# A change to a kernel

A Trainium2 kernel in raw Bass. Each change is traced through the code before it is run; then its result is given, and at the end why.

## The inputs

From the reference program:

~~~python
D_MODEL = 1024
BATCH = 1
SEQ = 1024
DEPTH = 1
DEC_BATCH = 8
DEC_SEQ = 1
PAST_LEN = 2048
PAGE_SIZE = 128
HEAD_DIM = 64
N_HEADS_SB = 8
SB_WIDTH = N_HEADS_SB * HEAD_DIM
SB_BLOCK = 128
SB_BIAS_INIT = -6.0
DIL_CONFIGS = ((128, 1), (512, 4), (2048, 16))
N_DIL_GROUPS = len(DIL_CONFIGS)
HEADS_PER_GROUP = 4
DIL_GROUP_WIDTH = HEADS_PER_GROUP * HEAD_DIM
DIL_WIDTH = N_DIL_GROUPS * DIL_GROUP_WIDTH
IN_SPLITS = (SB_WIDTH,) * 3 + (DIL_WIDTH,) * 3 + (D_MODEL,) * 2
IN_WIDTH = sum(IN_SPLITS)
ROPE_THETA = 10000.0
RMS_EPS = 1e-6
N_EXPERTS = 64
N_EXPERT_GROUPS = 8
TOPK_GROUPS = 4
TOP_K = 8
D_EXPERT = 256
D_SHARED = 256
ROUTED_SCALE = 2.5
MOE_BLOCK_PROMPT = 128
MOE_BLOCK_SAMPLE = 8
kernel_name = 'hybrid_stickbreak_dilated_moe_step'
F32 = jnp.float32
_drawn_inputs = setup_inputs
def setup_inputs(seed: int = 0) -> dict:
    key = jax.random.key(seed)
    ks = iter(jax.random.split(key, 32))
    def nrm(shape, scale=1.0):
        return jax.random.normal(next(ks), shape, jnp.float32) * scale
    def gain(shape):
        return 1.0 + nrm(shape, 0.02)
    n_pages = PAST_LEN // PAGE_SIZE
    n_used = DEC_BATCH * n_pages
    n_pool = n_used + max(1, n_used // 4)
    inp = {}
    inp['x_prompt'] = nrm((BATCH, SEQ, D_MODEL))
    inp['x_sample'] = nrm((DEC_BATCH, DEC_SEQ, D_MODEL))
    inp['cache_sb_kv'] = nrm((DEPTH, n_pool, PAGE_SIZE, 2, N_HEADS_SB, HEAD_DIM))
    inp['page_table'] = jax.random.permutation(next(ks), n_pool)[:n_used].reshape(DEC_BATCH, n_pages).astype(jnp.int32)
    for g, (win, _) in enumerate(DIL_CONFIGS):
        inp['cache_win%d_kv' % g] = nrm((DEPTH, DEC_BATCH, min(win, PAST_LEN), 2, HEADS_PER_GROUP, HEAD_DIM))
    inp['norm1_g'] = gain((DEPTH, D_MODEL))
    inp['w_in'] = nrm((DEPTH, D_MODEL, IN_WIDTH), D_MODEL ** -0.5)
    inp['qn_g'] = gain((DEPTH, HEAD_DIM))
    inp['kn_g'] = gain((DEPTH, HEAD_DIM))
    inp['sb_bias'] = SB_BIAS_INIT + nrm((DEPTH, N_HEADS_SB), 0.1)
    inp['w_br_a'] = nrm((DEPTH, SB_WIDTH, D_MODEL), SB_WIDTH ** -0.5)
    inp['w_br_b'] = nrm((DEPTH, DIL_GROUP_WIDTH, D_MODEL), DIL_GROUP_WIDTH ** -0.5)
    inp['w_out'] = nrm((DEPTH, D_MODEL, D_MODEL), D_MODEL ** -0.5)
    inp['norm2_g'] = gain((DEPTH, D_MODEL))
    inp['w_router'] = nrm((DEPTH, D_MODEL, N_EXPERTS), D_MODEL ** -0.5)
    inp['router_bias'] = nrm((DEPTH, N_EXPERTS), 0.01)
    inp['w_e_gate'] = nrm((DEPTH, N_EXPERTS, D_MODEL, D_EXPERT), D_MODEL ** -0.5)
    inp['w_e_up'] = nrm((DEPTH, N_EXPERTS, D_MODEL, D_EXPERT), D_MODEL ** -0.5)
    inp['w_e_down'] = nrm((DEPTH, N_EXPERTS, D_EXPERT, D_MODEL), D_EXPERT ** -0.5)
    inp['w_s_gate'] = nrm((DEPTH, D_MODEL, D_SHARED), D_MODEL ** -0.5)
    inp['w_s_up'] = nrm((DEPTH, D_MODEL, D_SHARED), D_MODEL ** -0.5)
    inp['w_s_down'] = nrm((DEPTH, D_SHARED, D_MODEL), D_SHARED ** -0.5)
    return inp
def setup_inputs(seed=0):
    import zlib
    import numpy as np
    out = dict(_drawn_inputs(seed))
    spreads = {}
    factors = {'qn_g': 3.554, 'kn_g': 3.178}
    for name, (base, spread) in spreads.items():
        noise = np.random.default_rng([zlib.crc32(name.encode()), seed]).standard_normal(out[name].shape)
        drawn = base * np.exp(spread * noise) if base else spread * noise
        out[name] = __import__('jax').numpy.asarray(drawn.astype(out[name].dtype))
    for name, factor in factors.items():
        out[name] = (out[name] * factor).astype(out[name].dtype)
    return out
~~~

## The kernel

This version passes the check below. Parts that the changes do not touch are left out, as marked.

~~~python
import math
from contextlib import ExitStack
import numpy as np
import concourse.bass as bass
from concourse import mybir
ALU = mybir.AluOpType
ACT = mybir.ActivationFunctionType
F32 = mybir.dt.float32
F32R = mybir.dt.float32r
I32 = mybir.dt.int32
AX_X = mybir.AxisListType.X
P = 128
D = 1024
S = 1024
NS = 8
T = S + NS
NT = S // P + 1
PAST = 2048
PAGE = 128
NPAGES = PAST // PAGE
HD = 64
SBH = 8
SBW = SBH * HD
# ... lines 24 to 26 left out
GH = 4
# ... lines 28 to 38 left out
NBLK = -(-((T * TOPK + E * (BLK - 1)) // BLK) // TURN) * TURN
SLOTS = NBLK * BLK
WHOLE = 4
SURE = T * TOPK // BLK // WHOLE * WHOLE
# ... lines 43 to 55 left out
def build(nc, a, o):
# ... lines 57 to 61 left out
    scratch = dict(
        ht=dram("ht_scratch", [P, KC * T]),
        samp=dram("samp_scratch", [NS, 3 * SBW + 3 * DW]),
        dv=dram("dv_scratch", [S, DW]),
        znew=dram("znew_scratch", [NS, NG * GH]),
        mde=dram("mde_scratch", [NS * NG * GH, 3]),
        od=dram("od_scratch", [NG, T, GW + 2 * GH]),
        x1=dram("x1_scratch", [T, D]),
        x2=dram("x2_scratch", [T, D]),
        h2=dram("h2_scratch", [T + 1, D]),
# ... lines 72 to 75 left out
    with ExitStack() as ctx:
# ... lines 77 to 89 left out
        with ExitStack() as attention:
            turned = attention.enter_context(nc.sbuf_tensor("turned", [P, 20, S], F32))
            phase_project(nc, a, o, scratch, ident, turned)
            oT = attention.enter_context(nc.sbuf_tensor("oT", [P, SBH // 2, T], F32))
            odT = attention.enter_context(nc.sbuf_tensor("odT", [P, GW // P, T], F32))
            phase_sample_window(nc, a, o, scratch, ident)
            phase_prompt_window(nc, a, o, scratch, ident, turned, odT)
            phase_stick(nc, a, o, scratch, turned, oT)
            nc.clear_and_free_semaphores(held)
            nc.all_engine_barrier()
            phase_gate(nc, a, o, scratch, turned, oT, odT)
# ... lines 101 to 105 left out
def phase_project(nc, a, o, sc, ident, turned):
# ... lines 107 to 113 left out
    with ExitStack() as ctx:
# ... lines 115 to 124 left out
        hT = sb("hT", [P, KC, T])
# ... lines 126 to 161 left out
        def stores(i):
# ... lines 163 to 170 left out
            if n >= 3:
                for half in range(items[i]["w"] // GW):
# ... lines 173 to 180 left out
                    w0 = r0 - (S - min(WIN[g], S))
# ... lines 182 to 186 left out
        with nc.Block() as block:
# ... lines 188 to 292 left out
            def _(dve):
# ... lines 294 to 308 left out
                    dve.scalar_tensor_tensor(h[:m, t % 2, :], xin[:m, t % 2, :], r, gain[:m, :], ALU.mult, ALU.mult).then_inc(h_ready, 1)
                for i in range(NI):
                    if not items[i]["normed"]:
                        continue
                    n, t = items[i]["n"], items[i]["t"]
                    m = rows_of(t)
                    x = stage[:m, i % NSTAGE, :]
                    xh = x.rearrange("p (h d) -> p h d", d=HD)
                    dve.wait_ge(sqr_ready, n_normed[i + 1])
                    dve.tensor_reduce(hss[:m, :], sqr[:m, :].rearrange("p (h d) -> p h d", d=HD), AX_X, ALU.add).then_inc(sqr_used, 1)
                    dve.wait_ge(hrms_ready, n_normed[i + 1])
                    chain(dve.reciprocal(hrs[:m, :], hrms[:m, :]))
                    chain(dve.tensor_tensor(xh, xh, hrs[:m, :].unsqueeze(2).broadcast_to([m, 8, HD]), ALU.mult))
                    chain(dve.tensor_tensor(x, x, qkgain[:m, n - 3, :], ALU.mult))
                    x4 = x.rearrange("p (h a d) -> p h a d", a=2, d=32)
                    A = ropeA[:m, :].rearrange("p (h a d) -> p h a d", a=2, d=32)
                    B = ropeB[:m, :].rearrange("p (h a d) -> p h a d", a=2, d=32)
                    c3 = cos[:m, t, :].unsqueeze(1).broadcast_to([m, 16, 32])
                    s3 = sin[:m, t, :].unsqueeze(1).broadcast_to([m, 8, 32])
                    dve.tensor_tensor(ropeA[:m, :].rearrange("p (h d) -> p h d", d=32), x.rearrange("p (h d) -> p h d", d=32), c3, ALU.mult)
                    dve.tensor_tensor(B[:, :, 0, :], x4[:, :, 1, :], s3, ALU.mult)
                    chain(dve.tensor_tensor(B[:, :, 1, :], x4[:, :, 0, :], s3, ALU.mult))
                    dve.tensor_tensor(x4[:, :, 0, :], A[:, :, 0, :], B[:, :, 0, :], ALU.subtract)
                    dve.tensor_tensor(x4[:, :, 1, :], A[:, :, 1, :], B[:, :, 1, :], ALU.add).then_inc(normed, 1)
            @block.tensor
            def _(pe):
                pe.wait_ge(consts_in, 28 * 16)
                for t in range(NT):
                    m = rows_of(t)
                    pe.wait_ge(h_ready, t + 1)
                    if t >= 2:
                        pe.wait_ge(hT_copied, t - 1)
                    hv = h[:m, t % 2, :].rearrange("p (q c) -> p c q", c=KC)
                    for c in range(KC):
                        last = pe.transpose(pT[:, 2 * (t % 2) + c // 4, (c % 4) * P:(c % 4) * P + m], hv[:, c, :], ident[:m, :m])
                    last.then_inc(hT_psum, 1)
                pe.wait_ge(hT_copied, NT)
                for i in range(NI + 2):
                    if i < NI:
                        n, t, w = items[i]["n"], items[i]["t"], items[i]["w"]
                        m = rows_of(t)
                        if t == 0:
                            pe.wait_ge(w_loaded[n % 2], 16 * (n // 2 + 1))
                        if i >= 4:
                            pe.wait_ge(stage_ready, i - 3)
                        for c in range(KC):
                            last = pe.matmul(pP[:m, i % 4, :w], hT[:, c, t * P:t * P + m], wbuf[:, n % 2, c, :w],
                                             start=(c == 0), stop=(c == KC - 1))
                        last.then_inc(p_ready, 1)
                    j = i - 2
                    if j >= 0 and items[j]["turned"]:
                        if items[j]["normed"]:
                            pe.wait_ge(normed, n_normed[j + 1])
                        else:
                            pe.wait_ge(stage_ready, j + 1)
                        if n_turned[j] >= 4:
                            pe.wait_ge(turn_copied, n_turned[j] - 3)
                        for c in range(4):
                            last = pe.transpose(pT[:, n_turned[j] % 4, c * P:(c + 1) * P],
                                                stage[:, j % NSTAGE, c * P:(c + 1) * P], ident[:, :])
                        last.then_inc(turn_psum, 1)
def phase_stick(nc, a, o, sc, turned, oT):
    QC = 512
    R = 2
    RZ = 3
    items = []
    for hp in range(SBH // 2):
        for c in range(S // QC):
            top = (c + 1) * QC // P - 1
            for kb in range(top, -1, -1):
                off = max(0, kb * P - c * QC)
                items.append(dict(hp=hp, c=c, kb=kb, off=off, first=kb == top, last=kb == 0, diag=kb * P >= c * QC,
                                  prev=min(QC, off + P) if kb * P >= c * QC else 0))
    NI = len(items)
    n_diag = [sum(x["diag"] for x in items[:i]) for i in range(NI + 1)]
    GP = 4
    NPC = NPAGES // GP
    NKB, NVB = 4, 5
    V_LAG = 7
    L = 5
# ... lines 389 to 395 stand in the diff
        return s if rest == 0 and 0 <= s < NS else None
    pool_kv = a["cache_sb_kv"][0].rearrange("n p a h d -> n p a (h d)")
    n_pool = pool_kv.shape[0]
    with ExitStack() as ctx:
        sb = lambda name, shape, dt=F32: ctx.enter_context(nc.sbuf_tensor(name, shape, dt))
        sem = sc["semaphore"]
        v = sb("v_rows", [P, S // P, SBW])
        bias = sb("bias", [P, SBH])
        ntri = sb("ntri", [P, P])
        nones = sb("nones", [P, P])
        before = sb("before", [P, P])
        low = sb("low", [P, R, 2, QC])
        soft = sb("soft", [P, R, 2, QC])
        later = sb("later", [P, 2, 2, QC])
        prob = sb("prob", [P, R, 2, QC])
        spare = turned[:, 8:, :].rearrange("p a b -> p (a b)")
        K1, Q1 = NKB * GP * SBW, (NKB * GP + 2) * SBW
        kbuf = spare[:, :K1].rearrange("p (n j d) -> p n j d", n=NKB, j=GP)
        q = spare[:, K1:Q1].rearrange("p (n d) -> p n d", n=2)
        prod = spare[:, Q1:Q1 + GP * SBW].rearrange("p (j d) -> p j d", j=GP)
        vbuf = sb("vbuf", [P, NVB, GP, SBW])
        pages = sb("pages", [1, NS * NPAGES], I32)
        s_z = sb("s_z", [P, 2, NPAGES, SBH])
        s_low = sb("s_low", [P, NPAGES, SBH])
        s_soft = sb("s_soft", [P, 2, NPAGES, SBH])
        s_logit = sb("s_logit", [P, NPAGES, SBH])
        s_prob = sb("s_prob", [P, 2, NPAGES, SBH])
        pZ = ctx.enter_context(nc.psum_tensor("pZ", [P, RZ, 2, QC], F32))
# ... lines 424 to 430 stand in the diff
        low_ready = sem("p_low_ready")
        exp_ready = sem("p_exp_ready")
        ln_ready = sem("p_ln_ready")
        soft_ready = sem("p_soft_ready")
        soft_masked = sem("p_soft_masked")
        later_ready = sem("p_later_ready")
        sums_ready = sem("p_sums_ready")
        prob_ready = sem("p_prob_ready")
        prob_masked = sem("p_prob_masked")
        pv_done = sem("p_pv_done")
        out_copied = sem("p_out_copied")
        pages_in = sem("s_pages_in")
        q_in = [sem(f"s_q_in{i}") for i in range(2)]
        k_in = [sem(f"s_k_in{i}") for i in range(NKB)]
        vs_in = [sem(f"s_v_in{i}") for i in range(NVB)]
        s_prod_ready = sem("s_prod_ready")
        s_score_ready = sem("s_score_ready")
        s_z_ready = sem("s_z_ready")
        s_low_ready = sem("s_low_ready")
        s_exp_ready = sem("s_exp_ready")
        s_ln_ready = sem("s_ln_ready")
        s_soft_ready = sem("s_soft_ready")
        s_sums_ready = sem("s_sums_ready")
        s_logit_ready = sem("s_logit_ready")
        s_prob_ready = sem("s_prob_ready")
        s_v_used = sem("s_v_used")
        s_out_copied = sem("s_out_copied")
        with nc.Block() as block:
            @block.sync
            def _(sp):
                sp.dma_start(pages[:, :], a["page_table"].rearrange("s (n a) -> a (s n)", a=1)).then_inc(pages_in, 16)
                sp.dma_start(bias[:, :], a["sb_bias"].broadcast_to([P, SBH])).then_inc(consts_in, 16)
                sp.dma_start(ntri[:, :], a["ntri"]).then_inc(consts_in, 16)
                sp.dma_start(nones[:, :], a["nones"]).then_inc(consts_in, 16)
                sp.dma_start(before[:, :], a["before"]).then_inc(consts_in, 16)
                sp.dma_start(v[:, :, :], o[2][0, 0, :, 1].rearrange("(t p) h d -> p t (h d)", p=P)).then_inc(v_in, 16)
                sp.wait_ge(pages_in, 16)
                for n in range(NS * NPC + V_LAG):
                    if n < NS * NPC:
                        s, c = divmod(n, NPC)
                        if c == 0:
                            if s >= 2:
                                sp.wait_ge(s_prod_ready, NPC * (s - 1))
                            sp.dma_start(q[:, s % 2, :], sc["samp"][s:s + 1, 0:SBW].broadcast_to([P, SBW])).then_inc(q_in[s % 2], 16)
                        if n >= NKB:
                            sp.wait_ge(s_prod_ready, n - NKB + 1)
                        for j in range(GP):
                            pg = sp.value_load(pages[0:1, n * GP + j:n * GP + j + 1], min_val=0, max_val=n_pool - 1)
                            sp.dma_start(kbuf[:, n % NKB, j, :], pool_kv[bass.ds(pg, 1), :, 0, :].rearrange("n p d -> (n p) d")).then_inc(k_in[n % NKB], 16)
                    m = n - V_LAG
                    if m >= 0:
                        if m >= NVB:
                            sp.wait_ge(s_v_used, m - NVB + 1)
                        for j in range(GP):
                            pg = sp.value_load(pages[0:1, m * GP + j:m * GP + j + 1], min_val=0, max_val=n_pool - 1)
                            sp.dma_start(vbuf[:, m % NVB, j, :], pool_kv[bass.ds(pg, 1), :, 1, :].rearrange("n p d -> (n p) d")).then_inc(vs_in[m % NVB], 16)
            @block.vector
            def _(dve):
                dve.wait_ge(consts_in, 64)
                for i in range(-1, TICKS):
                    j = i - 1
                    if 0 <= j < NI:
                        off, h = items[j]["off"], 2 * items[j]["hp"]
                        dve.wait_ge(ln_ready, j + 1)
                        if j >= R:
                            dve.wait_ge(sums_ready, j - R + 1)
                            dve.wait_ge(later_ready, j - R + 1)
                        for par in range(2):
                            last = dve.scalar_tensor_tensor(soft[:, j % R, par, off:], pZ[:, j % RZ, par, off:], bias[:, h + par:h + par + 1],
                                                            low[:, j % R, par, off:], ALU.add, ALU.max)
                        last.then_inc(soft_ready, 1)
                    j = i - 3
                    if 0 <= j < NI and items[j]["last"]:
                        it = items[j]
                        dve.wait_ge(pv_done, j + 1)
                        dve.tensor_copy(oT[:, it["hp"], it["c"] * QC:(it["c"] + 1) * QC], pO[:, :]).then_inc(out_copied, 1)
                    for c in range(NPC):
                        s = at(i, PRODUCT[c])
                        if s is not None:
                            n = s * NPC + c
                            if c == 0:
                                dve.wait_ge(q_in[s % 2], 16 * (s // 2 + 1))
                            dve.wait_ge(k_in[n % NKB], 16 * GP * (n // NKB + 1))
                            if n:
                                dve.wait_ge(s_score_ready, n)
                            dve.tensor_tensor(prod[:, :, :], kbuf[:, n % NKB], q[:, s % 2, :].unsqueeze(1).broadcast_to([P, GP, SBW]),
                                              ALU.mult).then_inc(s_prod_ready, 1)
                        s = at(i, SCORE[c])
                        if s is not None:
                            n = s * NPC + c
                            dve.wait_ge(s_prod_ready, n + 1)
                            if s >= 2:
                                dve.wait_ge(s_logit_ready, s - 1)
                            dve.tensor_reduce(s_z[:, s % 2, c * GP:(c + 1) * GP, :].rearrange("p a h -> p (a h)"),
                                              prod[:, :, :].rearrange("p a (h d) -> p (a h) d", d=HD), AX_X, ALU.add).then_inc(s_score_ready, 1)
                    s = at(i, LOW)
                    if s is not None:
                        z = s_z[:, s % 2, :, :]
                        dve.wait_ge(s_score_ready, NPC * (s + 1))
                        dve.tensor_tensor(z, z, bias[:, :].unsqueeze(1).broadcast_to([P, NPAGES, SBH]), ALU.add).then_inc(s_z_ready, 1)
                        dve.wait_ge(s_z_ready, s + 1)
                        if s:
                            dve.wait_ge(s_soft_ready, s)
                        dve.tensor_scalar(s_low[:, :, :], z, 30.0, None, ALU.min).then_inc(s_low_ready, 1)
                    s = at(i, SOFT)
                    if s is not None:
                        dve.wait_ge(s_ln_ready, s + 1)
                        if s >= 2:
                            dve.wait_ge(s_sums_ready, s - 1)
                        dve.tensor_tensor(s_soft[:, s % 2, :, :], s_low[:, :, :], s_z[:, s % 2, :, :], ALU.max).then_inc(s_soft_ready, 1)
                    s = at(i, LOGIT)
                    if s is not None:
                        dve.wait_ge(s_sums_ready, s + 1)
                        if s:
                            dve.wait_ge(s_prob_ready, s)
                        dve.tensor_tensor(s_logit[:, :, :], s_sums.rearrange("p (a h) -> p a h", h=SBH), s_z[:, s % 2, :, :],
                                          ALU.add).then_inc(s_logit_ready, 1)
                    j = i + 1
                    if j < NI:
                        off, h = items[j]["off"], 2 * items[j]["hp"]
                        dve.wait_ge(z_ready, j + 1)
                        if j >= R:
                            dve.wait_ge(soft_ready, j - R + 1)
                        for par in range(2):
                            last = dve.tensor_scalar(low[:, j % R, par, off:], pZ[:, j % RZ, par, off:], bias[:, h + par:h + par + 1], 30.0,
# ... lines 556 to 564 stand in the diff
                for i in range(NI + 1):
                    if i < NI:
                        it = items[i]
                        off, prev = it["off"], it["prev"]
                        pool.wait_ge(soft_ready, i + 1)
                        if it["diag"]:
                            d = soft[:, i % R, :, off:off + P]
                            pool.tensor_tensor(d, d, before[:, :].unsqueeze(1).broadcast_to([P, 2, P]), ALU.mult).then_inc(soft_masked, 1)
                            pool.wait_ge(soft_masked, n_diag[i + 1])
                        kk = it["kb"] % 2
                        dst, old, s_ = later[:, kk], later[:, 1 - kk], soft[:, i % R]
                        if i:
                            pool.wait_ge(sums_ready, i)
                        last = None
                        if prev > off:
                            last = pool.tensor_copy(dst[:, :, off:prev], s_[:, :, off:prev])
                        if prev < QC:
                            pool.wait_ge(later_ready, i)
                            last = pool.tensor_tensor(dst[:, :, prev:], old[:, :, prev:], s_[:, :, prev:], ALU.add)
                        last.then_inc(later_ready, 1)
                    j = i - 1
                    if j >= 0 and items[j]["diag"]:
                        pool.wait_ge(prob_ready, j + 1)
                        d = prob[:, j % R, :, items[j]["off"]:items[j]["off"] + P]
                        pool.tensor_tensor(d, d, before[:, :].unsqueeze(1).broadcast_to([P, 2, P]), ALU.mult).then_inc(prob_masked, 1)
            @block.scalar
            def _(act):
                act.wait_ge(consts_in, 64)
                for i in range(-1, TICKS):
                    if 0 <= i < NI:
                        off = items[i]["off"]
                        act.wait_ge(low_ready, i + 1)
                        act.activation(low[:, i % R, :, off:], low[:, i % R, :, off:], ACT.Exp).then_inc(exp_ready, 1)
                    j = i - 2
                    if 0 <= j < NI:
                        off, h = items[j]["off"], 2 * items[j]["hp"]
                        act.wait_ge(sums_ready, j + 1)
                        if j >= R:
                            act.wait_ge(pv_done, j - R + 1)
                        for par in range(2):
                            last = act.activation(prob[:, j % R, par, off:], pZ[:, j % RZ, par, off:], ACT.Exp, bias=bias[:, h + par:h + par + 1])
                        last.then_inc(prob_ready, 1)
                    s = at(i, PROB)
                    if s is not None:
                        act.wait_ge(s_logit_ready, s + 1)
                        if s >= 2:
                            act.wait_ge(s_v_used, NPC * (s - 1))
                        act.activation(s_prob[:, s % 2, :, :], s_logit[:, :, :], ACT.Exp).then_inc(s_prob_ready, 1)
                    s = at(i, LN)
                    if s is not None:
                        act.wait_ge(s_low_ready, s + 1)
                        act.activation(s_low[:, :, :], s_low[:, :, :], ACT.Exp).then_inc(s_exp_ready, 1)
                    if 0 <= i < NI:
                        off = items[i]["off"]
                        act.wait_ge(exp_ready, i + 1)
                        act.activation(low[:, i % R, :, off:], low[:, i % R, :, off:], ACT.Ln, bias=1.0).then_inc(ln_ready, 1)
                    if s is not None:
                        act.wait_ge(s_exp_ready, s + 1)
                        act.activation(s_low[:, :, :], s_low[:, :, :], ACT.Ln, bias=1.0).then_inc(s_ln_ready, 1)
            @block.tensor
            def _(pe):
                pe.wait_ge(consts_in, 64)
                pe.wait_ge(v_in, 16)
                for i in range(-1, TICKS):
                    j = i - 3
                    if 0 <= j < NI:
                        it = items[j]
                        off = it["off"]
                        pe.wait_ge(prob_ready, j + 1)
                        if it["diag"]:
                            pe.wait_ge(prob_masked, n_diag[j + 1])
                        n = it["hp"] * (S // QC) + it["c"]
                        if it["first"] and n:
                            pe.wait_ge(out_copied, n)
                        for par in range(2):
                            last = pe.matmul(pO[64 * par:64 * par + 64, off:], v[:, it["kb"], (2 * it["hp"] + par) * HD:(2 * it["hp"] + par + 1) * HD],
                                             prob[:, j % R, par, off:], start=it["first"], stop=it["last"], skip_group_check=True)
                        last.then_inc(pv_done, 1)
                    j = i - 1
                    if 0 <= j < NI:
                        it = items[j]
                        off, prev = it["off"], it["prev"]
                        pe.wait_ge(soft_ready, j + 1)
                        if it["diag"]:
                            pe.wait_ge(soft_masked, n_diag[j + 1])
                        for par in range(2):
                            last = pe.matmul(pZ[:, j % RZ, par, off:], ntri[:, :], soft[:, j % R, par, off:], start=False, stop=True, skip_group_check=True)
                        if not it["first"] and prev < QC:
                            pe.wait_ge(later_ready, j)
                            for par in range(2):
                                last = pe.matmul(pZ[:, j % RZ, par, prev:], nones[:, :], later[:, 1 - it["kb"] % 2, par, prev:],
                                                 start=False, stop=True, skip_group_check=True)
                        last.then_inc(sums_ready, 1)
                    j = i + 1
                    if j < NI:
                        it = items[j]
                        if j >= RZ:
                            pe.wait_ge(prob_ready, j - RZ + 1)
                        for par in range(2):
                            b = 64 * par
                            last = pe.matmul(pZ[:, j % RZ, par, it["off"]:], turned[b:b + 64, 4 + it["hp"], it["kb"] * P:(it["kb"] + 1) * P],
# ... lines 666 to 671 stand in the diff
                        if s:
                            pe.wait_ge(s_logit_ready, s)
                        pe.matmul(s_sums, ntri[:, :], s_soft[:, s % 2, :, :].rearrange("p a h -> p (a h)"), start=True, stop=True,
                                  skip_group_check=True)
                        for p in range(1, NPAGES):
                            last = pe.matmul(s_sums[:, :p * SBH].rearrange("p (a h) -> p a h", h=SBH), nones[:, :],
# ... lines 678 to 698 stand in the diff
    Q0, K0, V0 = 3 * SBW, 3 * SBW + DW, 3 * SBW + 2 * DW
    with ExitStack() as ctx:
        sb = lambda name, shape, dt=F32: ctx.enter_context(nc.sbuf_tensor(name, shape, dt))
        sem = sc["semaphore"]
        kv = sb("kv_win", [P, NS, NG, 2 * GW])
        q = sb("q_win", [P, NS, DW])
        new = sb("new_rows", [NS, 3 * DW])
        prod = sb("prod_win", [P, 2, GW])
        prodn = sb("prod_new", [NS, DW])
        z = sb("z_win", [P, NR])
        znew = sb("z_new", [NS, NG * GH])
        zt = sb("z_turned", [NR, P + 1])
        mde = sb("mde", [NR, 3])
        nmax = sb("nmax", [NR, 1])
        mden = sb("mden", [NS, NG * GH, 3])
        em = sb("em", [P, NS, NG * GH, NS])
        vnew = sb("v_new_part", [NS, NG, GW])
        packed = sb("packed_win", [NS, NG, GW + 2 * GH])
        pA = ctx.enter_context(nc.psum_tensor("pA_win", [P, 512], F32))
        pB = ctx.enter_context(nc.psum_tensor("pB_win", [P, 512], F32))
        pV = ctx.enter_context(nc.psum_tensor("pV_win", [P, 2, 512], F32))
        q_in = sem("w_q_in")
        new_in = sem("w_new_in")
        kv_in = [sem(f"w_kv_in{g}") for g in range(NG)]
        prod_ready = sem("w_prod_ready")
        z_ready = sem("w_z_ready")
        step = sem("w_step")
        znew_ready = sem("w_znew_ready")
        znew_out = sem("w_znew_out")
        znew_back = sem("w_znew_back")
        zt_psum = sem("w_zt_psum")
        nmax_ready = sem("w_nmax_ready")
        e_ready = sem("w_e_ready")
        mde_ready = sem("w_mde_ready")
        mde_out = sem("w_mde_out")
        mde_back = sem("w_mde_back")
        e_psum = sem("w_e_psum")
        em_zero = sem("w_em_zero")
        em_ready = sem("w_em_ready")
        pv_done = sem("w_pv_done")
        packed_ready = sem("w_packed_ready")
        packed_out = sem("w_packed_out")
        with nc.Block() as block:
            @block.sync
            def _(sp):
                sp.dma_start(new[:, :], sc["samp"][:, Q0:]).then_inc(new_in, 16)
                for s in range(NS):
                    sp.dma_start(q[:, s, :], sc["samp"][s:s + 1, Q0:Q0 + DW].broadcast_to([P, DW])).then_inc(q_in, 16)
                for g in range(NG):
                    for s in range(NS):
                        src = caches[g][0, s].rearrange("(p r) a h d -> p r (a h d)", r=DIL[g])[:, 0, :]
                        sp.dma_start(kv[:, s, g, :], src).then_inc(kv_in[g], 16)
                sp.wait_ge(znew_ready, 1)
                sp.dma_start(sc["znew"], znew[:, :]).then_inc(znew_out, 16)
                sp.wait_ge(znew_out, 16)
                sp.dma_start(zt[:, P:P + 1], sc["znew"].rearrange("s (n a) -> (s n) a", a=1)).then_inc(znew_back, 16)
                sp.wait_ge(mde_ready, 1)
                sp.dma_start(sc["mde"], mde[:, :]).then_inc(mde_out, 16)
                sp.wait_ge(mde_out, 16)
                sp.dma_start(mden[:, :, :], sc["mde"].rearrange("(s n) c -> s n c", s=NS)).then_inc(mde_back, 16)
                sp.wait_ge(packed_ready, 1)
                for g in range(NG):
                    sp.dma_start(sc["od"][g, S:T, :], packed[:, g, :]).then_inc(packed_out, 16)
                sp.wait_ge(packed_out, 16 * NG)
            @block.gpsimd
            def _(pool):
                pool.memset(em[:, :, :, :], 0.0).then_inc(em_zero, 1)
            @block.vector
            def _(dve):
                steps = [0]
                def chain(ins):
                    steps[0] += 1
                    ins.then_inc(step, 1)
                    dve.wait_ge(step, steps[0])
                dve.wait_ge(new_in, 16)
                chain(dve.tensor_tensor(prodn[:, :], new[:, :DW], new[:, DW:2 * DW], ALU.mult))
                dve.tensor_reduce(znew[:, :], prodn[:, :].rearrange("p (n d) -> p n d", d=HD), AX_X, ALU.add).then_inc(znew_ready, 1)
                dve.wait_ge(q_in, 16 * NS)
                k = 0
                for g in range(NG):
                    dve.wait_ge(kv_in[g], 16 * NS)
                    for s in range(NS):
# ... lines 781 to 783 left out
                        dve.tensor_reduce(z[:, c:c + GH], prod[:, k % 2, :].rearrange("p (h d) -> p h d", d=HD), AX_X, ALU.add).then_inc(z_ready, 1)
# ... lines 785 to 788 left out
                chain(dve.tensor_reduce(mde[:, 0:1], zt[:, :], AX_X, ALU.max))
# ... lines 790 to 802 left out
                for g in range(NG):
                    dve.tensor_tensor(packed[:, g, :GW], pV[:NS, g // 2, (g % 2) * GW:(g % 2 + 1) * GW], vnew[:, g, :], ALU.add)
# ... lines 805 to 827 left out
def phase_prompt_window(nc, a, o, sc, ident, turned, odT):
    STEP = [min(d, S // P) for d in DIL]
    items = []
    for g in range(NG):
        for r in range(STEP[g]):
            for b in range(S // STEP[g] // P):
# ... lines 834 to 842 left out
    with ExitStack() as ctx:
# ... lines 844 to 859 left out
        pS = ctx.enter_context(nc.psum_tensor("pS_d", [P, 2, 2, GH // 2, 2 * P], F32))
# ... lines 861 to 882 left out
        with nc.Block() as block:
            @block.sync
            def _(sp):
                sp.dma_start(band[:, :], a["band"]).then_inc(consts_in, 16)
                sp.dma_start(pairs[:, :], a["pairs"]).then_inc(consts_in, 16)
                for i in range(NI + 2):
# ... lines 889 to 897 left out
                    if j >= 0:
                        it = items[j]
                        sp.wait_ge(packed_ready, j + 1)
                        sp.dma_start(token_rows(sc["od"][it["g"], :S, :], it, it["b"]), packed[:, j % 3, :]).then_inc(packed_out[j % 3], 16)
# ... lines 902 to 909 left out
            def _(pe):
                for i in range(NI + 2):
                    if i < NI:
# ... lines 913 to 916 left out
                        for h in range(GH):
# ... lines 918 to 920 left out
                            last = pe.matmul(pS[:, i % 2, h % 2, h // 2, :nk * P], qt, kt, start=True, stop=True)
# ... lines 922 to 983 left out
            def _(dve):
# ... lines 985 to 990 left out
                for i in range(NI + 2):
                    if i < NI:
# ... lines 993 to 1002 left out
                        dve.tensor_tensor(e[:, i % 2, :, :nk * P].rearrange("p (a b) n -> p b a n", b=2), pS[:, i % 2, :, :, :nk * P],
                                          mask.unsqueeze(1).unsqueeze(1).broadcast_to([P, 2, GH // 2, nk * P]), ALU.add).then_inc(s_masked, 1)
# ... lines 1005 to 1007 left out
                        chain(dve.tensor_reduce(packed[:, i % 3, GW:GW + GH], ev, AX_X, ALU.max))
# ... lines 1009 to 1013 left out
                for t in range(NT):
# ... lines 1015 to 1022 left out
                    chain(dve.tensor_tensor(den[:m, :], wd[:m, 0, :], wd[:m, 1, :], ALU.add))
                    chain(dve.tensor_tensor(den[:m, :], den[:m, :], wd[:m, 2, :], ALU.add))
# ... lines 1025 to 1032 left out
                    chain(dve.tensor_tensor(part[:m, 0, :], part[:m, 0, :], part[:m, 1, :], ALU.add))
                    dve.tensor_tensor(mixed[:m, t % 2, :], part[:m, 0, :], part[:m, 2, :], ALU.add).then_inc(mixed_ready, 1)
def phase_gate(nc, a, o, sc, turned, oT, odT):
    NC = T // 3
    G0 = 3 * SBW + 3 * DW
    flat = turned[:, :, :].rearrange("p a b -> p (a b)")
    hT = flat[:, :KC * T].rearrange("p (c t) -> p c t", c=KC)
    mixT = flat[:, KC * T:2 * KC * T].rearrange("p (c t) -> p c t", c=KC)
    w_view = a["w_in"][0].rearrange("(p c) n -> p c n", c=KC)
    NI = KC * 3
    with ExitStack() as ctx:
# ... lines 1044 to 1062 left out
        with nc.Block() as block:
            @block.sync
            def _(sp):
                sp.dma_start(flat[:, :KC * T], sc["ht"]).then_inc(h_in, 16)
# ... lines 1067 to 1081 left out
            def _(pe):
                pe.wait_ge(h_in, 16)
                for i in range(NI):
# ... lines 1085 to 1097 left out
                    for k, (w, x, nk) in enumerate(((wa, oT, SBW // P), (wb, odT, GW // P))):
# ... lines 1099 to 1121 left out
            def _(pool):
                pool.memset(zero[:, :], 0.0).then_inc(zero_set, 1)
                for i in range(NI):
                    f, n = divmod(i, 3)
                    pool.wait_ge(half_ready, 2 * (i + 1))
                    pool.tensor_tensor(mixT[:, f, n * NC:(n + 1) * NC], half[:, i % 2, 0, :], half[:, i % 2, 1, :], ALU.add).then_inc(mix_ready, 1)
def phase_out(nc, a, o, sc, ident, turned, scores):
    flat = turned[:, :, :].rearrange("p a b -> p (a b)")
    h2T = flat[:, :KC * T].rearrange("p (c t) -> p c t", c=KC)
    mixT = flat[:, KC * T:2 * KC * T].rearrange("p (c t) -> p c t", c=KC)
    with ExitStack() as ctx:
# ... lines 1133 to 1164 left out
        with nc.Block() as block:
            @block.sync
            def _(sp):
# ... lines 1168 to 1171 left out
                sp.dma_start(sc["h2"][T:T + 1, :], zero[:, :]).then_inc(zero_out, 16)
# ... lines 1173 to 1243 left out
            def _(dve):
# ... lines 1245 to 1250 left out
                for t in range(NT):
# ... lines 1252 to 1256 left out
                    dve.tensor_tensor(x1[:m, t % 2, :], pY[:m, t % 2, :], x[:m, t % 2, :], ALU.add).then_inc(x1_ready, 1)
# ... lines 1258 to 1262 left out
def phase_shared(nc, a, o, sc, turned):
    NC = T // 3
    NF = DE // P
    h2T = turned[:, :, :].rearrange("p a b -> p (a b)")[:, :KC * T].rearrange("p (c t) -> p c t", c=KC)
    with ExitStack() as ctx:
# ... lines 1268 to 1272 left out
        hid = sb("hid_s", [P, NF, T])
# ... lines 1274 to 1285 left out
        with nc.Block() as block:
# ... lines 1287 to 1334 left out
            def _(dve):
# ... lines 1336 to 1339 left out
                for t in range(NT):
# ... lines 1341 to 1345 left out
                    dve.tensor_tensor(x2[:m, t % 2, :], pY[:m, t % 2, :], x1[:m, t % 2, :], ALU.add).then_inc(x2_ready, 1)
def phase_route(nc, a, o, sc, ident, scores, dest, weight, expert_row, slot_token, slot_token_tail):
    W = NT * E
    with ExitStack() as ctx:
# ... lines 1350 to 1352 left out
        before = sb("before_r", [P, P])
        ones = sb("ones_r", [P, P])
        earlier = sb("earlier", [P, EG, EG])
# ... lines 1356 to 1407 left out
        with nc.Block() as block:
# ... lines 1409 to 1425 left out
            def _(pool):
                pool.memset(fill[:, :], T).then_inc(fill_set, 1)
# ... lines 1428 to 1449 left out
            def _(dve):
# ... lines 1451 to 1457 left out
                chain(dve.tensor_tensor(sel[:, :, :], scores[:, :, :], bc(rbias[:, :].unsqueeze(1), [P, NT, E]), ALU.add))
# ... lines 1459 to 1461 left out
                chain(dve.tensor_tensor(grp[:, :, :].rearrange("p t g -> p (t g)"), tops[:, :, 0], tops[:, :, 1], ALU.add))
# ... lines 1463 to 1468 left out
                chain(dve.tensor_tensor(gt[:, :, :, :], gt[:, :, :, :], eq[:, :, :, :], ALU.add))
                chain(dve.tensor_reduce(rank[:, :, :].rearrange("p t g -> p (t g)"), gt[:, :, :, :].rearrange("p t g h -> p (t g) h"), AX_X, ALU.add))
                chain(dve.tensor_scalar(rank[:, :, :], rank[:, :, :], float(TOPG), None, ALU.is_lt))
                chain(dve.tensor_scalar(gpen[:, :, :], rank[:, :, :], BIG, -BIG, ALU.mult, ALU.add))
# ... lines 1473 to 1476 left out
                chain(dve.tensor_tensor(s4, s4, g4, ALU.add))
# ... lines 1478 to 1486 left out
                chain(dve.tensor_reduce(wsum[:, :], w[:, :, :], AX_X, ALU.add))
                chain(dve.scalar_tensor_tensor(wsum[:, :], wsum[:, :], 1.0, valid[:, :], ALU.add, ALU.subtract))
# ... lines 1489 to 1492 left out
                for t in range(NT):
                    ins = dve.tensor_tensor(cum[:, t + 1, :], cum[:, t, :], mask[:, t, :], ALU.add)
# ... lines 1495 to 1500 left out
                for j in range(-(-T // BLK)):
                    chain(dve.scalar_tensor_tensor(nblk[:, :], count[:, :], float(j * BLK), nblk[:, :], ALU.is_gt, ALU.add))
                chain(dve.tensor_tensor_scan(end[:, :], ones[:, :E], nblk[:, :], 0.0, ALU.mult, ALU.add))
                chain(dve.tensor_scalar(hit[:, :], end[:, :], number[:, 0:1], None, ALU.is_le))
                chain(dve.tensor_reduce(eb[:, 0:1], hit[:, :], AX_X, ALU.add))
                chain(dve.tensor_scalar(eb[:, 1:2], eb[:, 0:1], float(E - 1), None, ALU.min))
                chain(dve.tensor_scalar(turn_used[:, :], turn_first[:, :], end[:, E - 1:E], None, ALU.is_lt))
                chain(dve.tensor_reduce(turns[:, :], turn_used[:, :], AX_X, ALU.add))
                dve.tensor_copy(ebi[:, :], eb[:, 1:2]).then_inc(eb_ready, 1)
                dve.tensor_scalar(turnsi[:, :], turns[:, :], -2.0, None, ALU.add).then_inc(eb_ready, 1)
                chain(dve.tensor_tensor(begin[:, :], end[:, :], nblk[:, :], ALU.subtract))
                chain(dve.tensor_scalar(begin[:, :], begin[:, :], float(BLK), 1.0, ALU.mult, ALU.add))
                chain(dve.tensor_tensor(slot[:, :8, :], pP[:, 0, :].rearrange("p (t e) -> p t e", e=E), bc(begin[:, :].unsqueeze(1), [P, 8, E]), ALU.add))
                chain(dve.tensor_tensor(slot[:, 8, :], pP[:, 1, :E], begin[:, :], ALU.add))
# ... lines 1515 to 1518 left out
                dve.tensor_scalar(dest[:, :], d8[:, :, :].rearrange("p t k -> p (t k)"), -1.0, None, ALU.add).then_inc(dest_ready, 1)
# ... lines 1520 to 1530 left out
def phase_experts(nc, a, o, sc, ident, expert_row, slot_token, slot_token_tail):
# ... lines 1532 to 1538 left out
    with ExitStack() as ctx:
# ... lines 1540 to 1573 left out
        with nc.Block() as block:
            def load_last(eng):
                assert T * TOPK > 2 * U * BLK
# ... lines 1577 to 1746 left out
def phase_combine(nc, a, o, sc, dest, weight):
    R = 8
    with ExitStack() as ctx:
# ... lines 1750 to 1757 left out
        with nc.Block() as block:
# ... lines 1759 to 1785 left out
            def _(dve):
                for t in range(NT):
                    m = rows_of(t)
                    dve.wait_ge(acc_in[t % 2], 16 * (t // 2 + 1))
                    for k in range(TOPK):
                        n = t * TOPK + k
                        dve.wait_ge(part_in[n % R], 16 * (n // R + 1))
                        dve.scalar_tensor_tensor(acc[:m, t % 2, :], part[:m, n % R, :], weight[:m, n:n + 1], acc[:m, t % 2, :],
                                                 ALU.mult, ALU.add).then_inc(added, 1)
# ... lines 1795 to 1798 left out
_OUTS = ([(1, S, D), (NS, 1, D), (1, 1, S, 2, SBH, HD), (1, NS, 1, 2, SBH, HD)]
         + [s for w in WIN for s in ((1, 1, min(w, S), 2, GH, HD), (1, NS, w, 2, GH, HD))])
def shape_constants():
# ... lines 1802 to 1810 left out
    c["valid"] = (tok < T).astype(np.float32)
# ... lines 1812 to 1817 left out
    share = DIL[2] // (S // P)
# ... lines 1819 to 1822 left out
    pos[:S] = np.arange(S)
    pos[S:] = PAST
# ... lines 1825 to 1842 left out
~~~

## The check

Each version is built for the chip and then run in the instruction-level simulator with its race detector on. The run must end, and the outputs must be finite and agree with the reference within bounds. A version can fail by a data race, a semaphore race, a deadlock, NaN or inf, wrong values, a read of memory that it has not written, or a refusal by the build. The simulator fills memory that was never written with NaN and refuses most reads of bytes that still belong to an earlier tile.

## Change 1, to the kernel above

~~~diff
--- before.py
+++ after.py
@@ -389,7 +389,7 @@
     PRODUCT = [0, 1, 2, 3]
     SCORE = [1, 2, 3, 4]
     LOW, LN, SOFT, SUMS, LOGIT, PROB = L, L + 1, L + 2, L + 3, L + 4, L + 5
-    VALUES = [L + 6, L + 6, L + 7, L + 7]
+    VALUES = [L + 5, L + 6, L + 7, L + 8]
     TICKS = max(NI + 5, (NS - 1) * L + VALUES[-1] + 1)
     def at(i, step):
         s, rest = divmod(i - step, L)
@@ -424,7 +424,7 @@
         pO = ctx.enter_context(nc.psum_tensor("pO", [P, QC], F32))
         pS = ctx.enter_context(nc.psum_tensor("pS", [P, 512], F32))
         s_sums = pS[:, :NPAGES * SBH]
-        s_out = pS[:, NPAGES * SBH:NPAGES * SBH + NS * 8]
+        s_out = pS[:, NPAGES * SBH:NPAGES * SBH + NS * 8 * NPC].rearrange("p (n b c) -> p n b c", b=2, c=NPC)
         consts_in = sem("p_consts_in")
         v_in = sem("p_v_in")
         z_ready = sem("p_z_ready")
@@ -556,9 +556,9 @@
                                                      ALU.add, ALU.min)
                         last.then_inc(low_ready, 1)
                 dve.wait_ge(s_v_used, NS * NPC)
-                view = s_out.rearrange("p (s c b) -> p b c s", c=4, b=2)
+                view = s_out.rearrange("p (s n) b c -> p b n s c", n=SBH // 2)
                 for b in range(2):
-                    dve.tensor_copy(oT[64 * b:64 * b + 64, :, S:T], view[64 * b:64 * b + 64, b, :, :]).then_inc(s_out_copied, 1)
+                    dve.tensor_reduce(oT[64 * b:64 * b + 64, :, S:T], view[64 * b:64 * b + 64, b], AX_X, ALU.add).then_inc(s_out_copied, 1)
             @block.gpsimd
             def _(pool):
                 pool.wait_ge(consts_in, 64)
@@ -666,6 +666,20 @@
                                              turned[b:b + 64, it["hp"], it["c"] * QC + it["off"]:(it["c"] + 1) * QC],
                                              start=True, stop=True, skip_group_check=True)
                         last.then_inc(z_ready, 1)
+                    for c in range(NPC):
+                        s = at(i, VALUES[c])
+                        if s is not None:
+                            m = s * NPC + c
+                            if c == 0:
+                                pe.wait_ge(s_prob_ready, s + 1)
+                            pe.wait_ge(vs_in[m % NVB], 16 * GP * (m // NVB + 1))
+                            for hp in range(SBH // 2):
+                                for j in range(GP):
+                                    last = pe.matmul(s_out[:, s * 4 + hp, :, c],
+                                                     vbuf[:, m % NVB, j, hp * P:(hp + 1) * P],
+                                                     s_prob[:, s % 2, c * GP + j, 2 * hp:2 * hp + 2],
+                                                     start=(hp == 0 and j == 0), stop=(j == GP - 1), skip_group_check=True)
+                            last.then_inc(s_v_used, 1)
                     s = at(i, SUMS)
                     if s is not None:
                         pe.wait_ge(s_soft_ready, s + 1)
@@ -678,21 +692,6 @@
                                              s_soft[:, s % 2, p:p + 1, :].broadcast_to([P, p, SBH]),
                                              start=False, stop=True, skip_group_check=True)
                         last.then_inc(s_sums_ready, 1)
-                    for c in range(NPC):
-                        s = at(i, VALUES[c])
-                        if s is not None:
-                            m = s * NPC + c
-                            if c == 0:
-                                pe.wait_ge(s_prob_ready, s + 1)
-                            pe.wait_ge(vs_in[m % NVB], 16 * GP * (m // NVB + 1))
-                            for hp in range(SBH // 2):
-                                for j in range(GP):
-                                    last = pe.matmul(s_out[:, (s * 4 + hp) * 2:(s * 4 + hp) * 2 + 2],
-                                                     vbuf[:, m % NVB, j, hp * P:(hp + 1) * P],
-                                                     s_prob[:, s % 2, c * GP + j, 2 * hp:2 * hp + 2],
-                                                     start=(c == 0 and hp == 0 and j == 0),
-                                                     stop=(c == NPC - 1 and j == GP - 1), skip_group_check=True)
-                            last.then_inc(s_v_used, 1)
 def phase_sample_window(nc, a, o, sc, ident):
     NR = NS * NG * GH
     caches = (a["cache_win0_kv"], a["cache_win1_kv"], a["cache_win2_kv"])
~~~

### Trace

1. Hunks in order.
 - VALUES goes from [11, 11, 12, 12] to [10, 11, 12, 13]. It moves the PE ticks of the four value groups and feeds TICKS.
 - `s_out` grows from 64 to 256 columns of `pS`, viewed as [P, 32, 2, 4].
 - The final DVE step becomes a `tensor_reduce` over c from `pS` into `oT[..., S:T]`.
 - The VALUES block on PE now stands before SUMS. It writes column (s*4+hp, :, c), with start on every c. It keeps the waits on `s_prob_ready` and `vs_in` and the increment of `s_v_used`.
 - The old block after SUMS is removed.

2. Extent. NPAGES*SBH = 128 and NS*8*NPC = 256, so `s_out` covers columns 128 to 383 of 512, inside one 2 KiB bank. The split (n b c) with b=2, c=4 gives n=32. The largest index is s*4+hp = 7*4+3 = 31. It does not overlap `s_sums` (columns 0 to 127). SBUF does not change.

3. Matmul shapes. The stationary operand is `vbuf[:, m % NVB, j, hp*P:(hp+1)*P]`, [128,128]. The moving operand is `s_prob[..., 2*hp:2*hp+2]`, [128,2]. The output `s_out[:, s*4+hp, :, c]` is [128,2] with a step of 4 fp32 elements. A strided fp32 PSUM output is legal. The Trainium skill's PSUM page calls it only slower and says it sets bits on the addressed columns only.

4. Does a start on each c destroy earlier results? For s=0, c=0, the matmul with hp=0, j=0 clears the bits of the whole bank in all four quadrants and writes columns (0, b, 0). j=1..3 then add. hp=1, j=0 has start False and finds its bits clear, so it overwrites, and j=1..3 add. hp=2 and 3 behave the same.
 For c=1 the start clears the bits again. The c=0 columns are finished and keep their data, since the same page says only bits are cleared. The c=1 columns are different ones, so no sum crosses a start. At s=7, c=3 the columns (28..31, b, 3) behave the same way. With c in the column index, no group has to survive another group's clear.

5. Do SUMS and VALUES cut into each other? SUMS of s runs at tick 5s+8, VALUES of s at 5s+10 to 5s+13. VALUES c=3 of s and SUMS of s+1 both fall at tick 5s+13. In the PE code VALUES comes first and finishes its 16 matmuls. Then SUMS issues `start=True` on 128 columns and its fifteen accumulations, also without a break. The next VALUES begins with its own start. SUMS's clear leaves the finished `s_out` data in place. Matmuls complete in program order, so the bit sequence is as written.

6. Bank conflict with LOGIT. DVE reads `s_sums` in the bank where PE writes `s_out`. For s=1, SUMS is at tick 13, after VALUES c=3 of s=0 in PE order, and increments `s_sums_ready` to 2. LOGIT of s=1 at tick 14 waits for 2, so both PE writes are complete.
 The next PE write to the bank is VALUES c=0 of s=1 at tick 15, behind `pe.wait_ge(s_prob_ready, s + 1)`, value 2. ACT raises that only after `act.wait_ge(s_logit_ready, s + 1)`, after LOGIT of s=1. There is no PE access to the bank at tick 14, since VALUES of s=0 ends at tick 13. Had the block stayed after SUMS, c=3 could have met LOGIT. With the new position it cannot.
 SUMS of s waits `s_logit_ready` s, which covers the previous read. The bank is ordered at every switch.

7. Deadlock from VALUES[0] = 10 = PROB? Take s=0, tick 10. PE stands at `s_prob_ready` 1, having issued pv of item 7, sums of item 9 and z of item 11. ACT before PROB at tick 10 needs `low_ready` 11, which DVE gives at tick 9 with z of item 10 from PE tick 9. It needs `sums_ready` 9 (item 8, PE tick 9) and `pv_done` 7 (item 6, PE tick 9). PROB then needs `s_logit_ready` 1 from DVE tick 9.
 DVE tick 9 needs `ln_ready` 9 (ACT tick 8), `pv_done` for item 6 where it is last, and `s_sums_ready` 1 from PE tick 8. GpSimd's `later_ready` depends on `soft_ready` and `sums_ready` of items already passed. Nothing in the chain needs PE past its stand. The same offsets hold at s=7, tick 45.

8. Does the shifted consumption starve SP? Value load m is issued at n=m+7, after a wait for products up to m+3. For m=0, product 3 is at DVE tick 3, and VALUES is at tick 10. For m=3, product 6 is at tick 7 and VALUES at tick 13. For m=31 there are no more key loads, and the last product wait was for product 27. `s_v_used` m-4 covers values group m-5, earlier in PE order.
 In the other direction, product n needs SP past v load n-8, which waits for values group n-13. For n=13 (s=3, c=1, tick 16) that is group 0 at tick 10. For n=16 (tick 20) it is group 3 at tick 13. There is slack of at least six ticks, so no cycle forms.

9. Slots and counters. m rises by tick (10, 11, 12, 13, 15, ...), so `s_v_used` still equals m+1 after group m. `vs_in[m % 5]` needs 64*(m//5+1), and the slot's next load is held by `s_v_used` m-NVB+1. One slot's four loads are its only increments in flight. `s_prob` with two slots: PROB s waits `s_v_used` 4(s-1), which covers groups of s-2. VALUES s-1 uses the other slot.

10. Do all groups run? NI = 4*(4+8) = 48 and TICKS = max(53, 35+13+1 = 49) = 53. The last VALUES is at tick 48. `dve.wait_ge(s_v_used, NS * NPC)` asks 32 and gets it. No SUMS follows tick 43, and PE's tail writes only `pO` and `pZ`, so the final read of the `pS` bank meets no writer.

11. The final view. `"p (s n) b c -> p b n s c"` with n=4 takes s as major, matching s*4+hp. Strides are b 4, n 8, s 32, c 1. `view[64*b:64*b+64, b]` is [64, 4, 8, 4], and AX_X sums c with stride 1. The output `oT[64*b:..., :, S:T]` is [64, 4, 8]: hp then s. Partition half b holds dims of head 2hp+b, and column b holds that head's weights. The values match the former sum over c, only the adding order differs.

12. Is that `tensor_reduce` legal? It has one PSUM input, fp32 output in SBUF, and equal start partitions 0 or 64. The input has three free dims, and the skill's SBUF page gives 4-D operand layouts. Other printed reduces flatten to two free dims, so a builder limit cannot be excluded; none is shown. Each of the 256 columns was written on all 128 partitions by step 4, so nothing unwritten is read.

13. Weighing. The riskiest new access is VALUES c=0 writing the `pS` bank just after LOGIT reads it. `pe.wait_ge(s_prob_ready, s + 1)` closes it through `s_logit_ready`, and c=3 is closed by standing before SUMS. Accumulation bits, slots, ticks and the final view all hold. The remainder is the rank of the reduce input. The forecast is that the version passes.

Verdict before the run: it passes the check (chance of passing: 90 in 100).

### Result

The version passed the check.

## Why change 1 passed

A near version failed with a data race:

~~~text
PsumBankConflict: PSUM bank conflict (core 0): DVE READ(pS) and the earlier PE WRITE(pS) both use PSUM bank 7, partitions 0-31, and nothing orders them: the earlier instruction is PE instruction #1490 and engine DVE is only synchronized with PE instructions through #1480.
Prior Instruction I-9691 :  PE Matmult out=[dt.float32@pS_set+131:[[512, 128], [4, 2]]] in=[dt.float32@s_prob_set+120:[[256, 128], [1, 2]], dt.float32@vbuf_set+7680:[[10240, 128], [1, 128]]] start_tensor_calc=False stop_tensor_calc=True tile_size=(128, 128) tile_position=(0, 0) 
[cut]
~~~

From that version to this one:

~~~diff
--- before.py
+++ after.py
@@ -390,5 +390,5 @@
     SCORE = [1, 2, 3, 4]
     LOW, LN, SOFT, SUMS, LOGIT, PROB = L, L + 1, L + 2, L + 3, L + 4, L + 5
-    VALUES = [L + 6, L + 7, L + 8, L + 9]
+    VALUES = [L + 5, L + 6, L + 7, L + 8]
     TICKS = max(NI + 5, (NS - 1) * L + VALUES[-1] + 1)
     def at(i, step):
@@ -667,16 +667,4 @@
                                              start=True, stop=True, skip_group_check=True)
                         last.then_inc(z_ready, 1)
-                    s = at(i, SUMS)
-                    if s is not None:
-                        pe.wait_ge(s_soft_ready, s + 1)
-                        if s:
-                            pe.wait_ge(s_logit_ready, s)
-                        pe.matmul(s_sums, ntri[:, :], s_soft[:, s % 2, :, :].rearrange("p a h -> p (a h)"), start=True, stop=True,
-                                  skip_group_check=True)
-                        for p in range(1, NPAGES):
-                            last = pe.matmul(s_sums[:, :p * SBH].rearrange("p (a h) -> p a h", h=SBH), nones[:, :],
-                                             s_soft[:, s % 2, p:p + 1, :].broadcast_to([P, p, SBH]),
-                                             start=False, stop=True, skip_group_check=True)
-                        last.then_inc(s_sums_ready, 1)
                     for c in range(NPC):
                         s = at(i, VALUES[c])
@@ -693,4 +681,16 @@
                                                      start=(hp == 0 and j == 0), stop=(j == GP - 1), skip_group_check=True)
                             last.then_inc(s_v_used, 1)
+                    s = at(i, SUMS)
+                    if s is not None:
+                        pe.wait_ge(s_soft_ready, s + 1)
+                        if s:
+                            pe.wait_ge(s_logit_ready, s)
+                        pe.matmul(s_sums, ntri[:, :], s_soft[:, s % 2, :, :].rearrange("p a h -> p (a h)"), start=True, stop=True,
+                                  skip_group_check=True)
+                        for p in range(1, NPAGES):
+                            last = pe.matmul(s_sums[:, :p * SBH].rearrange("p (a h) -> p a h", h=SBH), nones[:, :],
+                                             s_soft[:, s % 2, p:p + 1, :].broadcast_to([P, p, SBH]),
+                                             start=False, stop=True, skip_group_check=True)
+                        last.then_inc(s_sums_ready, 1)
 def phase_sample_window(nc, a, o, sc, ident):
     NR = NS * NG * GH
~~~

The weak point is the single PSUM bank of `pS`: PE writes `s_out` in it while DVE reads `s_sums` in it at LOGIT. The rule is from the PSUM skill page (two engines on one bank and quadrant collide whatever the address), and the message applies it.

The wait meant to order LOGIT after PE's writes to the bank is `dve.wait_ge(s_sums_ready, s + 1)`. DVE's other waits on PE before a LOGIT, such as `pv_done` for a last item, are not tied to the bank's writes, so every PE write to the bank should precede that increment or wait for LOGIT. In this version VALUES c=3 of s=0 runs at tick 8+5 = 13 and stands before SUMS of s=1 at tick 13. Its increment therefore covers it, and LOGIT of s=1 at tick 14 is safe. The next writes, VALUES c=0 of s=1 at tick 15, wait for `s_prob_ready` 2, which ACT gives only after `s_logit_ready` 2.

The near version had `VALUES = [L + 6, L + 7, L + 8, L + 9]` and SUMS first. Its c=3 of s=0 fell on tick 14, after SUMS of s=1 and with no wait tying it to LOGIT. The message's `pS_set+131` with step 4 is column 128 + 3, that is hp=0, c=3 of s=0; DVE was synchronized only through #1480, the write being #1490. The reader is LOGIT of s=1: DVE's only other reads of `pS` are the LOGITs of other s and the final reduce; LOGIT of s=0 precedes c=3 through `s_prob_ready`, later LOGITs wait for a later SUMS, and the reduce waits for all `s_v_used`. Counted back from #1490, #1480 is the last `pO` matmul of item 11, whose `pv_done` DVE waits for at tick 14 before LOGIT. By the code, either edit alone (not run) would still leave c=3 after SUMS.

On a chip. No chip run of this version is shown, and a pass in the simulator leaves that open.

The trace in hindsight. The forecast was right. Step 6 decided it, with the tick order of step 5: it named c=3 against LOGIT, which the near version's message bears out.

Step 10, "PE's tail writes only `pO` and `pZ`": after the last VALUES at tick 48, PE writes only `pO`, for items 46 and 47; the last `pZ` sums, item 47, come earlier in tick 48. Step 12, "Other printed reduces flatten to two free dims": `zt[:, :]`, `hit[:, :]` and `turn_used[:, :]` have one. Neither affects the result.

The pass settles, for builder and simulator, step 12's doubt about a reduce input with three free dims. No step rested on left-out lines.

To carry over. When PE work that shares a PSUM bank with a block read by DVE is moved to other ticks, check that each of its writes either precedes the increment that DVE waits on or waits for DVE's read, even where the columns are disjoint.
